# A change to a kernel

A Trainium2 kernel in Tile. Each change is traced through the code before it is run; then its result is given, and at the end why.

## The inputs

From the reference program:

~~~python
D_MODEL = 1024
BATCH = 1
SEQ = 512
DEPTH = 1
ATTN_HEADS = 8
ATTN_HD = 64
ATTN_WIDTH = ATTN_HEADS * ATTN_HD
DILATED_PATTERNS = ((128, 1), (512, 4), (2048, 16))
ATTN_BLOCK = 128
DN_HEADS = 4
DN_KD = 128
DN_VD = 128
DN_QK_WIDTH = DN_HEADS * DN_KD
DN_V_WIDTH = DN_HEADS * DN_VD
DN_CONV_DIM = 2 * DN_QK_WIDTH + DN_V_WIDTH
CONV_K = 4
DN_CHUNK = 64
D_MIX = ATTN_WIDTH + DN_V_WIDTH
IN_SPLITS = (ATTN_WIDTH, 2 * ATTN_WIDTH, 3 * ATTN_WIDTH,
             3 * ATTN_WIDTH + DN_CONV_DIM,
             3 * ATTN_WIDTH + DN_CONV_DIM + DN_V_WIDTH,
             3 * ATTN_WIDTH + DN_CONV_DIM + DN_V_WIDTH + DN_HEADS)
IN_COLS = 3 * ATTN_WIDTH + DN_CONV_DIM + DN_V_WIDTH + 2 * DN_HEADS
N_EXPERTS = 32
TOP_K = 4
D_EXPERT = 1024
SWIGLU_LIMIT = 7.0
SWIGLU_ALPHA = 1.702
MOE_BLOCK = 128
NORM_EPS = 1e-6
kernel_name = 'hybrid_dilated_attn_gdn_moe_adaln'
_drawn_inputs = setup_inputs
def setup_inputs(seed: int = 0) -> dict:
    key = jax.random.key(seed)
    ks = jax.random.split(key, 20)
    D, L, E, F = D_MODEL, DEPTH, N_EXPERTS, D_EXPERT
    nrm = jax.random.normal
    return {
        'x': nrm(ks[0], (BATCH, SEQ, D), jnp.float32),
        'c': nrm(ks[1], (BATCH, D), jnp.float32),
        'w_ada': nrm(ks[2], (L, D, 6 * D), jnp.float32) * (0.5 * D ** -0.5),
        'b_ada': nrm(ks[3], (L, 6 * D), jnp.float32) * 0.02,
        'norm1_w': 1.0 + 0.05 * nrm(ks[4], (L, D), jnp.float32),
        'w_in': nrm(ks[5], (L, D, IN_COLS), jnp.float32) * (D ** -0.5),
        'conv_w': nrm(ks[6], (L, CONV_K, DN_CONV_DIM), jnp.float32) * 0.5,
        'A_log': jnp.log(jax.random.uniform(ks[7], (L, DN_HEADS), jnp.float32, 1.0, 16.0)),
        'dt_bias': jax.random.uniform(ks[8], (L, DN_HEADS), jnp.float32, -4.5, -2.5),
        'dn_norm_w': 1.0 + 0.05 * nrm(ks[9], (L, DN_VD), jnp.float32),
        'w_out': nrm(ks[10], (L, D_MIX, D), jnp.float32) * (D_MIX ** -0.5),
        'norm2_w': 1.0 + 0.05 * nrm(ks[11], (L, D), jnp.float32),
        'w_router': nrm(ks[12], (L, D, E), jnp.float32) * (D ** -0.5),
        'b_router': nrm(ks[13], (L, E), jnp.float32) * 0.01,
        'w1': nrm(ks[14], (L, E, D, 2 * F), jnp.float32) * (D ** -0.5),
        'b1': nrm(ks[15], (L, E, 2 * F), jnp.float32) * 0.01,
        'w2': nrm(ks[16], (L, E, F, D), jnp.float32) * (F ** -0.5),
        'b2': nrm(ks[17], (L, E, D), jnp.float32) * 0.01,
        'final_norm_w': 1.0 + 0.05 * nrm(ks[18], (D,), jnp.float32),
    }
def setup_inputs(seed=0):
    import zlib
    import numpy as np
    out = dict(_drawn_inputs(seed))
    spreads = {}
    factors = {'norm1_w': 3.339,
     'dn_norm_w': 4.469,
     'b_router': 30.47,
     'b1': 64.0,
     'b2': 64.0,
     'norm2_w': 5.017}
    for name, (base, spread) in spreads.items():
        noise = np.random.default_rng([zlib.crc32(name.encode()), seed]).standard_normal(out[name].shape)
        drawn = base * np.exp(spread * noise) if base else spread * noise
        out[name] = __import__('jax').numpy.asarray(drawn.astype(out[name].dtype))
    for name, factor in factors.items():
        out[name] = (out[name] * factor).astype(out[name].dtype)
    return out
~~~

## The kernel

This version passes the check below. Parts that the changes do not touch are left out, as marked.

~~~python
from contextlib import ExitStack, contextmanager
import math
import concourse.bass as bass
import concourse.tile as tile
from concourse import mybir
from concourse._compat import with_exitstack
F32 = mybir.dt.float32
F32R = mybir.dt.float32r
BF16 = mybir.dt.bfloat16
I32 = mybir.dt.int32
U32 = mybir.dt.uint32
AF = mybir.ActivationFunctionType
OP = mybir.AluOpType
AX = mybir.AxisListType
PSUM = bass.MemoryType.PSUM
DRAM = bass.MemoryType.DRAM
P = 128
T = 512
NTB = T // P
D = 1024
KT = D // P
NEG = -1.0e30
EPS = 1e-6
ALPHA = 1.702
GATE_MAX = 7.0 * ALPHA / (1.0 + math.exp(-7.0 * ALPHA))
Z0, DK0, DQ0, DV0 = 3072, 2048, 1536, 2560
ROOM = [128, 128, 64, 64, 96, 64, 64, 192, 32, 96, 32, 160, 64, 64, 128, 64, 128, 64, 96, 64, 96, 64, 96, 32, 96, 64, 96, 64,
        32, 96, 64, 64]
SLOTS = sorted(range(2, 32), key=lambda i: -ROOM[i]) + [0, 1]
ROUNDS = [[(2, o) for o in range(0, r - 63, 64)] + ([(4, r - 32)] if r % 64 else []) for r in ROOM]
COLS, RG = [], []
# ... lines 32 to 35 left out
def tile_block(ctx: ExitStack, tc, x, c, w_ada, b_ada, norm1_w, w_in, conv_w, A_log, dt_bias, dn_norm_w,
               w_out, norm2_w, w_router, b_router, w1, b1, w2, b2, final_norm_w, tab, out):
    nc = tc.nc
    V, S, G, PE = nc.vector, nc.scalar, nc.gpsimd, nc.tensor
    x = x.rearrange("b t d -> (b t) d")
    out = out.rearrange("b t d -> (b t) d")
    w_ada, w_in, w_out = w_ada[0], w_in[0], w_out[0]
    const = ctx.enter_context(tc.tile_pool(name="const", bufs=1))
    dram = ctx.enter_context(tc.tile_pool(name="dram", bufs=1, space=DRAM))
    psx = ctx.enter_context(ExitStack())
    psm = psx.enter_context(tc.tile_pool(name="psm", bufs=1, space=PSUM))
    wp = ctx.enter_context(tc.tile_pool(name="wp", bufs=1, reuse_waits="tile"))
    wx = ctx.enter_context(ExitStack())
    ws = wx.enter_context(tc.tile_pool(name="ws", bufs=1, reuse_waits="tile"))
    mp = wx.enter_context(tc.tile_pool(name="mp", bufs=1))
    hx = ctx.enter_context(ExitStack())
    hp = hx.enter_context(tc.tile_pool(name="hp", bufs=1))
    ex = ctx.enter_context(ExitStack())
    ep = ex.enter_context(tc.tile_pool(name="ep", bufs=1, side="right"))
    def rawtile():
        return wp.tile([P, 2080], F32, name="raw", bufs=2)
    def bank(name, n=4):
        return psm.tile([P, n, 512 // n], F32, name=name, tag="x", bufs=6)
    flat = lambda t: t.rearrange("p a b -> p (a b)")
    def behind(i, name):
        tc.add_manual_dep(i, name, mybir.DependencyInfo(mybir.DependencyClass.NoSync, mybir.DependencyReason.DATA),
                          reason="order")
    @contextmanager
    def in_order(*engines):
        traced = nc.cur_bb.bb.instructions
        seen = {i.name for i in traced}
        yield
        kinds = {e.engine for e in engines}
        before = {}
        for i in nc.cur_bb.bb.instructions:
            if i.name in seen or i.engine not in kinds:
                continue
            if i.engine in before:
                behind(i, before[i.engine])
            before[i.engine] = i.name
    ident = const.tile([P, P], F32, name="ident")
    nc.sync.dma_start(ident, tab[:, 0:P])
    rows = ep.tile([120, P], F32, name="rows")
    S.dma_start(rows[0:8], c.rearrange("o (k p) -> (o k) p", p=P))
    S.dma_start(rows[8:56], b_ada.rearrange("o (k p) -> (o k) p", p=P))
    S.dma_start(rows[56:64], norm1_w.rearrange("o (k p) -> (o k) p", p=P))
    S.dma_start(rows[64:72], norm2_w.rearrange("o (k p) -> (o k) p", p=P))
    S.dma_start(rows[72:120], conv_w.rearrange("o j (k p) -> (o j k) p", p=P))
    xn = ep.tile([P, NTB, D], F32, name="xn")
    for b in range(NTB):
        nc.sync.dma_start(xn[:, b], x[b * P:(b + 1) * P, :])
    ones = const.tile([P, P], F32, name="ones")
    V.memset(ones, 1.0)
    epsc = const.tile([P, 1], F32, name="epsc")
    V.memset(epsc, EPS)
    mhalf = const.tile([P, 16], F32, name="mhalf")
    V.memset(mhalf, -0.5)
    cols = const.tile([P, 120], F32, name="cols")
    cond = const.tile([P, KT], F32, name="cond")
    S.activation(cond, mhalf[:, 0:KT], AF.Silu)
    pt = bank("cols_ps")
    PE.transpose(pt[:, 0, :120], rows, ident[:120, :120])
    V.tensor_copy(cols, pt[:, 0, :120])
    S.activation(cond, cols[:, 0:8], AF.Silu)
    hH = hp.tile([P, KT, T], F32R, name="hH")
    hL = hp.tile([P, KT, T], F32R, name="hL")
    xT = ep.tile([P, KT, T], F32, name="xT")
    st = const.tile([P, 16], F32, name="st")
    for b in range(NTB):
        S.activation(hL[:, 2 * b:2 * b + 2].rearrange("p k t -> p (k t)"), xn[:, b], AF.Square,
                     accum_out=st[:, b:b + 1])
        V.tensor_scalar(st[:, 4 + b:5 + b], st[:, b:b + 1], 1.0 / D, EPS, op0=OP.mult, op1=OP.add)
        G.tensor_tensor(st[:, 12 + b:13 + b], st[:, 4 + b:5 + b], mhalf[:, :1], op=OP.pow)
        V.tensor_scalar(xn[:, b], xn[:, b], st[:, 12 + b:13 + b], None, op0=OP.mult)
        for half in range(2):
            pt = bank("xT_ps")
            for i in range(4):
                k = half * 4 + i
                PE.transpose(pt[:, i], xn[:, b, k * P:(k + 1) * P], ident)
            S.copy(xT[:, half * 4:half * 4 + 4, b * P:(b + 1) * P], pt)
    def split(t, n, eng=V, pool=ws):
        wh = pool.tile([P, 2080], F32R, name="wH", bufs=2 if pool is ws else 1)[:, :n]
        wl = pool.tile([P, 2080], F32R, name="wL", bufs=2 if pool is ws else 1)[:, :n]
        for cs in (slice(0, n // 2), slice(n // 2, n)):
            S.copy(wh[:, cs], t[:, cs])
            eng.tensor_tensor(wl[:, cs], t[:, cs], wh[:, cs].bitcast(F32), op=OP.subtract)
        return wh, wl
    def unit(col, w, eng=V, pool=ws):
        r = rawtile()[:, :KT * w]
        nc.sync.dma_start(r.rearrange("p (k n) -> p k n", k=KT),
                          w_in[:, col:col + w].rearrange("(k p) n -> p k n", p=P))
        wh, wl = split(r, KT * w, eng, pool)
        return wh.rearrange("p (k n) -> p k n", k=KT), wl.rearrange("p (k n) -> p k n", k=KT)
    z1w = unit(Z0 + 260, 260, G, ep)
    mod1 = const.tile([P, 16], F32, name="mod1")
    a1 = const.tile([P, KT], F32, name="a1")
    pz = [bank("z_ps", 1) for b in range(NTB)]
    first = [psm.tile([P, 512], F32, name="mm", bufs=2) for j in range(2)]
    def modulation(k0, n):
        w, m = n * P, 16 // n
        acc = ep.tile([P, 2, w], F32, name="acc", tag="acc2", bufs=2)
        for kk in range(0, KT, m // 2):
            r = ep.tile([P, 2048], F32, name="raw0", bufs=3).rearrange("p (k s n) -> p k s n", s=2, n=w)
            for s in range(2):
                c0 = s * D + k0 * P
                nc.sync.dma_start(r[:, :, s], w_ada[kk * P:(kk + m // 2) * P, c0:c0 + w].rearrange("(k p) n -> p k n", p=P))
            for i in range(m // 2):
                k = kk + i
                if k == 0:
                    V.tensor_scalar(acc, r[:, i], cond[:, 0:1], None, op0=OP.mult)
                else:
                    V.scalar_tensor_tensor(acc, r[:, i], cond[:, k:k + 1], acc, op0=OP.mult, op1=OP.add)
        pm = bank("acc_ps", 1)[:, 0, 0:2 * n].rearrange("p (s i) -> p s i", s=2)
        for s in range(2):
            o = 8 + 8 * s + k0
            PE.matmul(pm[:, s], rows, ident[:120, o:o + n], start=(s == 0), stop=False, skip_group_check=True)
        for s in range(2):
            for i in range(n):
                last = PE.matmul(pm[:, s, i:i + 1], acc[:, s, i * P:(i + 1) * P], ones[:, 0:1], start=False,
                                 stop=(s == 1 and i == n - 1), skip_group_check=True)
        S.copy(mod1.rearrange("p (s k) -> p s k", s=2)[:, :, k0:k0 + n], pm)
        ks = slice(k0, k0 + n)
        if k0 + n == KT:
            V.scalar_tensor_tensor(a1[:, ks], mod1[:, 8 + k0:8 + k0 + n], 1.0, cols[:, 56 + k0:56 + k0 + n],
                                   op0=OP.add, op1=OP.mult)
        else:
            for k in range(k0, k0 + n):
                n1 = cols[:, 56 + k:57 + k]
                S.activation(a1[:, k:k + 1], mod1[:, 8 + k:9 + k], AF.Identity, bias=n1, scale=n1)
        for k in range(k0, k0 + n):
            S.activation(hH[:, k], xT[:, k], AF.Identity, bias=mod1[:, k:k + 1], scale=a1[:, k:k + 1])
            if k0 in (0, KT - n):
                V.tensor_scalar(xT[:, k], xT[:, k], a1[:, k:k + 1], mod1[:, k:k + 1], op0=OP.mult, op1=OP.add)
                V.tensor_tensor(hL[:, k], xT[:, k], hH[:, k].bitcast(F32), op=OP.subtract)
            else:
                S.activation(xT[:, k], xT[:, k], AF.Identity, bias=mod1[:, k:k + 1], scale=a1[:, k:k + 1])
                G.tensor_tensor(hL[:, k], xT[:, k], hH[:, k].bitcast(F32), op=OP.subtract)
        return last.ins
    def z_products(k):
        wh, wl = z1w
        for b in range(NTB):
            bs = slice(b * P, (b + 1) * P)
            PE.matmul(pz[b][:, 0, :260], hH[:, k, bs], wh[:, k], start=(k == 0), stop=False)
            PE.matmul(pz[b][:, 0, :260], hH[:, k, bs], wl[:, k], start=False, stop=False)
        for b in range(NTB):
            PE.matmul(pz[b][:, 0, :260], hL[:, k, b * P:(b + 1) * P], wh[:, k], start=False, stop=(k == KT - 1))
    def k_products(k):
        wh, wl = k0w
        for j in range(2):
            js = slice(j * P, (j + 1) * P)
            PE.matmul(first[j], wl[:, k, js], hH[:, k], start=(k == 0), stop=False)
            PE.matmul(first[j], wh[:, k, js], hH[:, k], start=False, stop=False)
            PE.matmul(first[j], wh[:, k, js], hL[:, k], start=False, stop=(k == KT - 1))
    modulation(0, 2)
    r = rawtile()[:, :2048]
    nc.sync.dma_start(r.rearrange("p (k n) -> p k n", k=KT), w_in[:, DK0:DK0 + 256].rearrange("(k p) n -> p k n", p=P))
    wh, wl = (ws.tile([P, 2080], F32R, name=n, bufs=2)[:, :2048] for n in ("wH", "wL"))
    S.copy(wh, r)
    k0w = [t.rearrange("p (k n) -> p k n", k=KT) for t in (wh, wl)]
    def k_split(k):
        ns = slice(k * 256, k * 256 + 512)
        G.tensor_tensor(wl[:, ns], r[:, ns], wh[:, ns].bitcast(F32), op=OP.subtract)
    for k in range(0, KT, 2):
        k_split(k)
    z_products(0)
    z_products(1)
    for k in (2, 4, 6):
        with tc.issue_after(modulation(k, 2)):
            k_products(k - 2)
            k_products(k - 1)
            z_products(k)
            z_products(k + 1)
    k_products(6)
    k_products(7)
    tabc = const.tile([P, 165], F32, name="tabc")
    nc.sync.dma_start(tabc, tab[:, 1536:1701])
    iotaE, esel, tieb, selF = (tabc[:, i:i + n] for i, n in ((0, 32), (32, 32), (64, 32), (96, 64)))
    pcol, hmask = tabc[:, 160:163], tabc[:, 163:165]
    tabb = ep.tile([P, 3, P], F32, name="tabb", tag="acc2", bufs=2)
    nc.sync.dma_start(tabb, tab[:, 1152:1536].rearrange("p (i n) -> p i n", i=3))
    beforeb = const.tile([P, P], BF16, name="beforeb")
    iotaS = const.tile([P, P], BF16, name="iotaS")
    onesb = const.tile([P, P], BF16, name="onesb")
    sel = const.tile([P, 32], BF16, name="sel")
    for dst, src in ((beforeb, tabb[:, 1]), (iotaS, tabb[:, 2]), (onesb, ones),
                     (sel, selF[:, 0:32])):
        G.tensor_copy(dst, src)
    ab = const.tile([P, 8], F32, name="ab")
    S.dma_start(ab[:, 0:4], A_log.to_broadcast([P, 4]))
    S.dma_start(ab[:, 4:8], dt_bias.to_broadcast([P, 4]))
    wr = const.tile([P, KT, 32], F32, name="wr")
    nc.sync.dma_start(wr, w_router[0].rearrange("(k p) e -> p k e", p=P))
    br = const.tile([P, 32], F32, name="br")
    S.dma_start(br, b_router.to_broadcast([P, 32]))
    ex.close()
    dx_ = ctx.enter_context(ExitStack())
    dn = dx_.enter_context(tc.tile_pool(name="dn", bufs=1, side="right", reuse_waits="tile"))
    tabm = dn.tile([P, 1024], F32, name="tabm")
    G.dma_start(tabm, tab[:, 128:1152])
    negm = dn.tile([P, P], BF16, name="negm")
    identb = dn.tile([P, P], BF16, name="identb")
    negf = dn.tile([P, P], F32, name="dnw")
    G.dma_start(negf, tab[:, 1152:1280])
    G.tensor_copy(negm, negf)
    G.tensor_copy(identb, ident)
    tri, after = tabm[:, 0:P], tabm[:, P:2 * P]
    bmask = tabm[:, 256:512].rearrange("p (i n) -> p i n", i=2)
    nab = tabm[:, 512:1024]
    def tw(name):
        return dn.tile([P, 4, P], F32, name=name, tag="tw", bufs=11)
    def by_channel(wu, j):
        wh, wl = wu
        ps = psm.tile([P, 512], F32, name="mm", bufs=2)
        js = slice(j * P, (j + 1) * P)
        for k in range(KT):
            PE.matmul(ps, wh[:, k, js], hH[:, k], start=(k == 0), stop=False)
            PE.matmul(ps, wh[:, k, js], hL[:, k], start=False, stop=False)
            PE.matmul(ps, wl[:, k, js], hH[:, k], start=False, stop=(k == KT - 1))
        return ps
    def by_token(wu, b, w):
        wh, wl = wu
        ps = psm.tile([P, 512], F32, name="mm", bufs=2)
        bs = slice(b * P, (b + 1) * P)
        for k in range(KT):
            PE.matmul(ps[:, :w], hH[:, k, bs], wh[:, k], start=(k == 0), stop=False)
            PE.matmul(ps[:, :w], hL[:, k, bs], wh[:, k], start=False, stop=False)
            PE.matmul(ps[:, :w], hH[:, k, bs], wl[:, k], start=False, stop=(k == KT - 1))
        return ps[:, :w]
    zs = dn.tile([P, NTB, 512], F32, name="zs")
    ba = const.tile([P, NTB, 8], F32, name="ba")
# ... lines 266 to 268 left out
    def conv(ps, ct, dst):
        w = lambda j: cols[:, 72 + 12 * j + ct:73 + 12 * j + ct]
        t, u = flat(tw("cv")), flat(tw("cu"))
        S.activation(t, ps, AF.Copy, scale=w(3))
        S.copy(u, ps)
        for j in range(3):
            d = 3 - j
            V.scalar_tensor_tensor(t[:, d:], u[:, :T - d], w(j), t[:, d:], op0=OP.mult, op1=OP.add)
        S.activation(dst, t, AF.Silu)
    vtok = dn.tile([P, NTB, 4, P], F32, name="vtok")
    ktok = dn.tile([P, NTB, 4, P], F32, name="ktok")
    qT = dn.tile([P, 4, T], F32, name="qT")
    kT = mp.tile([P, 4, T], F32, name="kT", tag="kX")
    sn = const.tile([P, 3, 8, NTB], F32, name="sn")
    def l2norm(pt, i, scale, dst):
        jk = tw("jk")
        for b in range(NTB):
            S.activation(jk[:, b], pt[:, b], AF.Square, accum_out=sn[:, 0, i, b:b + 1])
        V.tensor_scalar(sn[:, 1, i], sn[:, 0, i], EPS, scale, op0=OP.add, op1=OP.mult)
        G.tensor_tensor(sn[:, 2, i], sn[:, 1, i], mhalf[:, :NTB], op=OP.pow)
        V.tensor_tensor(dst, pt, sn[:, 2, i, :, None].to_broadcast([P, NTB, P]), op=OP.mult)
    macc = []
    def macc_pair(g):
        for half in range(2):
            t = flat(tw("macc"))
            V.memset(t, 0.0)
            nc.sync.dma_start(t[0:1, :], b_ada[:, (2 + g) * D + half * 512:(2 + g) * D + half * 512 + 512])
            macc.append(t)
    def mod_stream():
        macc_pair(0)
        for g in range(4):
            for kk in range(4):
                r = rawtile()[:, :2048].rearrange("p (k n) -> p k n", k=2)
                nc.sync.dma_start(r, w_ada[2 * kk * P:2 * (kk + 1) * P,
                                           (2 + g) * D:(3 + g) * D].rearrange("(k p) n -> p k n", p=P))
                for i in range(2):
                    k = 2 * kk + i
                    for half in range(2):
                        t = macc[2 * g + half]
                        rs = r[:, i, half * 512:half * 512 + 512]
                        if g == kk == 0 and half:
                            G.tensor_tensor(rs, rs, cond[:, k:k + 1].to_broadcast([P, 512]), op=OP.mult)
                            G.tensor_tensor(t, t, rs, op=OP.add)
                        else:
                            V.scalar_tensor_tensor(t, rs, cond[:, k:k + 1], t, op0=OP.mult, op1=OP.add)
                if kk == 2 and g < 3:
                    macc_pair(g + 1)
                yield
# ... lines 317 to 322 left out
    def take(n):
        ahead_.extend(unit(*c_, eng=V if nu[0] else G) for c_ in [next(cols_, None)] if c_)
        nu[0] += 1
        for _ in range(n):
            next(mods, None)
        return ahead_.pop(0)
# ... lines 329 to 361 left out
    dnw = dn.tile([P, P], F32, name="dnw")
    nc.sync.dma_start(dnw, dn_norm_w.to_broadcast([P, P]))
    sm = const.tile([P, 6, 16], F32, name="sm")
    beta, gg, beg = sm[:, 0], sm[:, 1], sm[:, 2]
    sp = const.tile([P, 4, 16], F32, name="sp")
# ... lines 367 to 369 left out
    V.tensor_scalar(t0, t0, 1.0, None, op0=OP.add)
# ... lines 371 to 374 left out
    V.tensor_scalar(t3, t2, 1.0, None, op0=OP.add)
# ... lines 376 to 378 left out
    V.tensor_tensor(t2, t2, t3, op=OP.mult)
    V.tensor_tensor(t0, t0, t2, op=OP.subtract)
    V.scalar_tensor_tensor(t1, t1, 0.0, t0, op0=OP.max, op1=OP.add)
# ... lines 382 to 389 left out
    BT = mp.tile([P, 16, P], F32, name="BT")
    IT = dn.tile([P, 16, P], F32, name="IT")
# ... lines 392 to 410 left out
    NB, BS, HC = 4, 32, 16
    da = dram.tile([16, NB, BS, BS], F32, name="da")
    db = dram.tile([16, P], F32, name="db")
    dx = dram.tile([16, NB, BS, BS], F32, name="dx")
    pb = bank("pb")
    PE.transpose(pb[:16, 0], beta, ident)
    X = mp.tile([P, 16, P], F32, name="X", tag="kX")
# ... lines 418 to 421 left out
    blk = dn.tile([P, 2, BS, HC], F32, name="blk", tag="av1")
# ... lines 423 to 444 left out
    for u in range(2):
        for base, dst in ((0, aq), (512, ak)):
            wu = take(2)
            for j in range(2):
                ps = by_channel(wu, j)
                t = dn.tile([P, T], F32, name="aqk", bufs=2) if u == j == 1 else mp.tile([P, T], F32, name="aqk", tag="h", bufs=8)
# ... lines 451 to 456 left out
        av.append(dn.tile([P, NTB, 256], F32, name=f"av{u}"))
# ... lines 458 to 472 left out
    bcp = wx.enter_context(tc.tile_pool(name="bcp", bufs=1, reuse_waits="tile"))
    bc = bcp.tile([P, 3 * D], F32, name="bc")
    gate2 = const.tile([P, D], F32, name="gate2")
# ... lines 476 to 478 left out
    def mods_bc():
        for i, t in enumerate(macc):
            ps = flat(bank("ps"))
            ns = slice(i * 512, i * 512 + 512)
            PE.matmul(ps, ones, t, start=True, stop=True)
            if i // 2 == 2:
                V.scalar_tensor_tensor(bc[:, ns], ps, 1.0, n2b[:, i * 512 - 2 * D:i * 512 - 2 * D + 512],
                                       op0=OP.add, op1=OP.mult)
            else:
                (S.copy if i else V.tensor_copy)(bc[:, ns] if i < 6 else gate2[:, ns.start - 3 * D:ns.stop - 3 * D], ps)
            yield
    wo = []
    def wo_load(u):
        r = rawtile()[:, :2048]
        nc.sync.dma_start(r.rearrange("p (k n) -> p k n", k=KT),
                          w_out[:, u * 256:u * 256 + 256].rearrange("(k p) n -> p k n", p=P))
        return r
    def wo_split(r):
        wo.append([t.rearrange("p (k n) -> p k n", k=KT) for t in split(r, 2048)])
    wo_raw = [wo_load(u) for u in range(2)]
    apx = ctx.enter_context(ExitStack())
    ap = apx.enter_context(tc.tile_pool(name="ap", bufs=1, reuse_waits="tile"))
    st_ = [dn.tile([P, 4, P], F32, name=f"st{i}") for i in range(2)]
    on = vtok
    kd = ap.tile([P, NTB - 1, 4, P], F32, name="kd")
# ... lines 504 to 506 left out
    def delta():
# ... lines 508 to 513 left out
        def finish(ch, o4, r):
            cs = slice(ch * P, (ch + 1) * P)
            V.tensor_tensor(o4, o4, r, op=OP.mult)
            if ch == 0:
                mD.extend(mp.tile([P, 4, T], F32R, name=n, tag=t) for n, t in (("mHd", "BT"), ("mLd", "kX")))
            mHd, mLd = mD
            pt = bank("pt")
            for h in range(4):
                PE.transpose(pt[:, h], o4[:, h], ident)
            V.tensor_copy(mHd[:, :, cs], pt)
            V.tensor_tensor(mLd[:, :, cs], pt, mHd[:, :, cs].bitcast(F32), op=OP.subtract)
# ... lines 525 to 535 left out
            def part(t, odd):
                return t.rearrange("p h (a o s) -> p h a o s", o=2, s=16 << si)[:, :, :, odd]
# ... lines 538 to 623 left out
    def item(p, b, po):
# ... lines 625 to 627 left out
        for hh in range(2):
# ... lines 629 to 631 left out
            pr = ap.tile([P, T], F32, name="pr", bufs=4)
            sc = ap.tile([P, 4], F32, name="sc", bufs=6)
# ... lines 634 to 638 left out
        for hh, (pr, sc) in enumerate(prs):
# ... lines 640 to 646 left out
        for hh in range(2):
# ... lines 648 to 650 left out
            pT = ap.tile([P, 4, P], F32, name="pT", bufs=4)
# ... lines 652 to 658 left out
        if b == NTB - 1:
            mH[p] = mp.tile([P, T], F32R, name="mH", tag="h", bufs=8)
            mL[p] = mp.tile([P, T], F32R, name="mL", tag="h", bufs=8)
            S.copy(mH[p], flat(po))
            V.tensor_tensor(mL[p], flat(po), mH[p].bitcast(F32), op=OP.subtract)
    def attention():
        live = []
        for s in range(19):
            if s < 16:
                if s % 4 == 0:
                    po = bank("po")
                live.append(item(s // 4, s % 4, po))
            for g in reversed(live):
                next(g, None)
            live = live[-3:]
            yield
    def router():
        psb = bank("psb", 1)
        a2c = const.tile([P, KT], F32, name="a2c")
# ... lines 678 to 694 left out
    def merge(*gens):
        n = max(c for _, c in gens)
        got = [0.0] * len(gens)
        for s in range(n):
            for i, (g, c) in enumerate(gens):
                got[i] += c / n
                while got[i] >= 1.0 - 1e-9:
                    got[i] -= 1.0
                    next(g, None)
        for g, _ in gens:
            for _ in g:
                pass
# ... lines 707 to 709 left out
    late = ctx.enter_context(tc.tile_pool(name="late", bufs=1, side="right", reuse_waits="tile"))
    op_ = wx.enter_context(tc.tile_pool(name="op", bufs=1, reuse_waits="tile"))
    E, HB, NR = 32, 64, 6
    NL, NM = 6, 7
    seq = [0]
    def rawx():
        s = seq[0] % (2 + NL + NM)
        seq[0] += 1
        if NL <= s < NL + 2:
            return rawtile()[:, :2048]
        pool, n = (late, NL) if s < NL else (moe, NM)
        return pool.tile([P, 2048], F32, name="raw", bufs=n)
    W = {}
    def load(which, e, src, upto=8, after=None):
        ts = W.setdefault((which, e), [])
        for i in range(len(ts), min(upto, 8 if which == 1 else 4)):
            t = rawx()
            if after is not None:
                G.tensor_copy(t[0:1, 0:1], after)
            if which == 1:
                nc.sync.dma_start(t, src[i * P:(i + 1) * P, :])
            else:
                nc.sync.dma_start(t.rearrange("p (k n) -> p k n", k=2),
                                  src[2 * i * P:2 * (i + 1) * P, :].rearrange("(k p) n -> p k n", p=P))
            ts.append(t)
    x1 = [op_.tile([P, D], F32, name=f"x1_{b}") for b in range(NTB)]
    for b in range(NTB):
        nc.sync.dma_start(x1[b], x[b * P:(b + 1) * P, :])
    h2d = dram.tile([T, D], F32, name="h2d")
    yd = dram.tile([T, D], F32, name="yd")
    lg = late.tile([P, NTB, E], F32, name="lg")
    s2 = late.tile([P, NTB, 8], F32, name="s2")
    mx8 = late.tile([P, NTB, 8], F32, name="mx8")
    ix8 = late.tile([P, NTB, 8], U32, name="ix8")
    ge = late.tile([P, NTB, 4], F32, name="ge")
    ixf = late.tile([P, NTB, 4], F32, name="ixf")
    o4 = late.tile([P, 2, NTB, 4, E], F32, name="o4", tag="o4")
    oh4, og4 = o4[:, 0], o4[:, 1]
    mkb = late.tile([P, 2, NTB, E], BF16, name="mkb")
    gt = late.tile([P, 2, NTB, E], F32, name="gt")
    by_e = lambda t: t.rearrange("p k e -> p e k")
    b1s = late.tile([P, 2048], BF16, name="b1s")
    b2s = late.tile([P, 1024], F32R, name="b2s")
    for i in range(4):
        f, ns = (oh4, og4)[i % 2].rearrange("p b k e -> p (b k e)"), slice(i * 512, i * 512 + 512)
# ... lines 755 to 760 left out
        q = op_.tile([P, 512], BF16, name="junk")
# ... lines 762 to 764 left out
    for i in range(2):
        f, ns = flat(op_.tile([P, 4, P], F32, name="hT", bufs=2)), slice(i * 512, i * 512 + 512)
# ... lines 767 to 771 left out
    plg = psm.tile([P, NTB, E], F32, name="plg", tag="x", bufs=6)
    def proj(u, b):
        bs = slice(b * P, b * P + P)
        cs = slice(u * 256, u * 256 + 256)
        wh, wl = wo[u]
        ps = psm.tile([P, 512], F32, name="mm", bufs=2)[:, :256]
        for k in range(8):
            PE.matmul(ps, mH[k][:, bs], wh[:, k], start=(k == 0), stop=False)
            PE.matmul(ps, mH[k][:, bs], wl[:, k], start=False, stop=False)
            PE.matmul(ps, mL[k][:, bs], wh[:, k], start=False, stop=(k == 7))
        t = op_.tile([P, 256], F32, name="gm", bufs=2)
        V.tensor_tensor(t, ps, gate1[:, cs], op=OP.mult)
        V.tensor_tensor(x1[b][:, cs], x1[b][:, cs], t, op=OP.add)
    def route_half(b, half, between=lambda: None):
        xh = x1[b][:, half * 512:half * 512 + 512]
        S.activation(op_.tile([P, 512], BF16, name="junk"), xh, AF.Square, accum_out=s2[:, b, half:half + 1])
        pt = bank("pt")
        for i in range(4):
            PE.transpose(pt[:, i], xh[:, i * P:(i + 1) * P], ident)
        hT = op_.tile([P, 4, P], F32, name="hT", bufs=2)
        (S.copy if half else V.tensor_copy)(hT, pt)
        between()
        for i in range(4):
            PE.matmul(plg[:, b], hT[:, i], wr[:, half * 4 + i], start=(b == 0 and half == 0 and i == 0),
                      stop=(b == NTB - 1 and half == 1 and i == 3), skip_group_check=True)
    def gates_of(b):
        V.tensor_scalar(ge[:, b], mx8[:, b, 0:4], mx8[:, b, 0:1], None, op0=OP.subtract)
        S.activation(ge[:, b], ge[:, b], AF.Exp, accum_out=s2[:, b, 2:3])
        V.reciprocal(s2[:, b, 3:4], s2[:, b, 2:3])
        V.tensor_scalar(ge[:, b], ge[:, b], s2[:, b, 3:4], 1.0 / ALPHA, op0=OP.mult, op1=OP.mult)
        V.tensor_tensor(og4[:, b], oh4[:, b], ge[:, b, :, None].to_broadcast([P, 4, E]), op=OP.mult)
        V.tensor_reduce(out=gt[:, 0, b], in_=by_e(og4[:, b]), axis=AX.X, op=OP.add)
    XA, stored = {}, []
    def scaled(b, c0, c1):
        if c0 == 0:
            XA[b] = op_.tile([P, D], F32, name="xa", bufs=4)
        G.tensor_tensor(XA[b][:, c0:c1], x1[b][:, c0:c1], a2[:, c0:c1], op=OP.mult)
    def top4(b, between=lambda: None):
        route_half(b, 1, between)
        V.tensor_tensor(s2[:, b, 4:5], s2[:, b, 0:1], s2[:, b, 1:2], op=OP.add)
# ... lines 812 to 817 left out
        V.max(out=mx8[:, b], in_=lg[:, b])
        V.max_index(out=ix8[:, b], in_max=mx8[:, b], in_values=lg[:, b])
# ... lines 820 to 824 left out
    def store(b):
        x1b, xa = x1[b], XA[b]
        V.scalar_tensor_tensor(xa, xa, s2[:, b, 6:7], shift2, op0=OP.mult, op1=OP.add)
        Q = nc.sync if b >= 2 else S
        w = Q.dma_start(h2d[b * P:(b + 1) * P, :], xa)
        with tc.issue_after(w.ins):
            stored.append(Q.dma_start(yd[b * P:(b + 1) * P, :], x1b).ins)
    def prefetch(n):
        load(1, 0, w1[0, 0], n)
        if n > 8:
            load(1, 1, w1[0, 1], n - 8)
    xacc = []
    pos0 = late.tile([P, NTB, 2], F32, name="pos0")
    def place(dst, mk, pp):
        V.scalar_tensor_tensor(dst, mk, -1024.0, pp, op0=OP.mult, op1=OP.add)
        V.tensor_scalar(dst, dst, 1024.0, None, op0=OP.add)
    OH = {}
    def first_place(b):
        pp = bank("pp", 1)[:, 0, 0:2]
        for a in range(b + 1):
            PE.matmul(pp, beforeb if a == b else onesb, mkb[:, 0, a, 0:2], start=(a == 0), stop=(a == b))
        place(pos0[:, b], mkb[:, 0, b, 0:2], pp)
        OH[b] = op_.tile([P, P], F32, name="oh0", bufs=4)
        V.tensor_scalar(OH[b], iotaS, pos0[:, b, 0:1], None, op0=OP.is_equal)
    def first_rows(b):
        if b == 0:
            xacc.extend(psm.tile([P, 512], F32, name="mm", bufs=2).rearrange("p (k s) -> p k s", k=4) for _ in range(2))
        for k in range(KT):
            PE.matmul(xacc[k // 4][:, k % 4], XA[b][:, k * P:(k + 1) * P], OH[b], start=(b == 0 and k % 4 == 0),
                      stop=(b == NTB - 1 and k % 4 == 3), skip_group_check=True)
# ... lines 855 to 875 left out
    rec0 = late.tile([P, NTB, 2, 6], BF16, name="rec0")
    def init_rec(r):
        n = r.shape[2]
        G.tensor_copy(r[:, :, :, 0], pcol[:, 0:1, None].to_broadcast([P, NTB, n]))
        for b in range(NTB):
            G.memset(r[:, b, :, 1], float(b - NTB))
        G.memset(r[:, :, :, 2], 1.0)
# ... lines 883 to 900 left out
    moe = ctx.enter_context(tc.tile_pool(name="moe", bufs=1, reuse_waits="tile"))
    tabs = moe.tile([P, 64], F32, name="tabs")
# ... lines 903 to 907 left out
    x0 = moe.tile([P, KT, P], F32, name="x0")
# ... lines 909 to 911 left out
    XT = {c: (x0, 1, o) for c, (_, o) in zip(COLS[0], ROUNDS[0])}
    psx.close()
    ps2 = ctx.enter_context(tc.tile_pool(name="ps2", bufs=1, space=PSUM, reuse_waits="tile"))
    AL = []
    def accumulator():
        AL.append(ps2.tile([P, 512], F32, name="acc", bufs=6))
        return AL[-1]
    def accumulators(rounds, bsel):
        accs = []
        for g, _ in rounds:
            ac = [accumulator() for _ in range(2 if g == 2 else 1)]
            w, r = D // g, P // g
            for j, a in enumerate(ac):
                for n in range(g):
                    b = b1s[:96].rearrange("p (a c) -> p a c", a=2)[:, j:j + 3 - len(ac), n * w:n * w + w]
                    PE.matmul(a[n * r:n * r + r].rearrange("p (a c) -> p a c", c=w), bsel(r), b, start=True, stop=False,
                              skip_group_check=True)
            accs.append(ac)
        return accs
    def sel_of(i):
        t = sel if i < 2 else selp
        return lambda r: t[:96, i:i + 1].to_broadcast([96, r])
    ACC = [accumulators(ROUNDS[0], sel_of(0))]
    idx = late.tile([P, len(RG)], U32, name="idx")
    gate = late.tile([P, len(RG)], F32, name="gate")
    part = {2: hmask[:, 1:2], 4: selF[:, 32:33]}
    gate2s, iotas = {}, {}
    for g, w in ((2, 512), (4, 256)):
        r = P // g
        gate2s[g] = moe.tile([P, w], F32, name=f"gate2_{g}")
        iotas[g] = moe.tile([P, g, r], BF16, name=f"iota{g}")
# ... lines 943 to 945 left out
    def positions(i):
        pp = ps2.tile([P, NTB, E], F32, name="tr", bufs=2)
        for b in range(NTB):
            for a in range(b + 1):
                PE.matmul(pp[:, b], beforeb if a == b else onesb, mkb[:, i, a], start=(a == 0), stop=(a == b))
        return pp
    def gate_parts(r, g):
        for i in range(3):
            V.tensor_copy(r[..., 3 + i], g)
            if i < 2:
                V.tensor_tensor(g, g, r[..., 3 + i], op=OP.subtract)
    def fill_lists(rounds, pos_of, rec_of, ix, go, gates=None):
        n = len(rounds)
        ohs, sl = {}, moe.tile([P, n, 6], F32, name="sl", tag="sl", bufs=2)
        for c0, c1 in ((0, 3), (3, 6)) if gates else ((0, 6),):
            if c0:
                gates()
            pl = ps2.tile([P, n, 6], F32, name="tr", bufs=2)
            for i, (g, o) in enumerate(rounds):
                if c0 == 0:
                    oh = ohs[i] = moe.tile([P, NTB, P], BF16, name="oh", bufs=4)
# ... lines 967 to 974 left out
            if c0 == 0:
                f = moe.tile([P, 2, n], F32, name="slf", tag="slf", bufs=2)
# ... lines 977 to 981 left out
        V.tensor_reduce(out=go, in_=sl[:, :, 3:6], axis=AX.X, op=OP.add)
    flat3 = lambda t: t.rearrange("p a b -> p (a b)")
    g0 = late.tile([P, NTB, 2], F32, name="g0")
    def first_gates():
        gates_of(NTB - 2)
        gates_of(NTB - 1)
        V.tensor_copy(g0, gt[:, 0, :, 0:2])
        gate_parts(rec0, g0)
# ... lines 990 to 994 left out
    rec = moe.tile([P, NTB, E, 6], BF16, name="rec")
    oe_ = moe.tile([P, 8 * E], F32, name="order").rearrange("p (i e) -> p i e", e=E)
    ev = moe.tile([P, 2, NR, E], F32, name="ev")
    NX = 4
    xg = [moe.tile([P, 512], F32, name=f"xg{i}") for i in range(NX)]
# ... lines 1000 to 1002 left out
    def transposed(src, name, g):
        m = 8 // g
        xs = moe.tile([P, 4, P], F32, name=name + "S", bufs=3)
        pt = ps2.tile([P, 4, P], F32, name="tr", bufs=2)
        for j in range(m):
            tc.keep_in_program_order(PE.transpose(pt[:, j], src[:, j * P:(j + 1) * P], ident))
        S.copy(xs[:, :m], pt[:, :m])
        return xs, g, 0
    XG, UT, AT = {}, {}, {}
    def gather(key, g, ix, t):
        t = t[:, :D // g]
        G.indirect_dma_start(out=t, out_offset=None, in_=h2d.rearrange("t (h d) -> (t h) d", h=g),
                             in_offset=bass.IndirectOffsetOnAxis(ap=ix, axis=0), bounds_check=g * T - 1, oob_is_err=False)
        XG[key] = t
    def of_channels(x, k, r):
        xs, g, o = x
        m = 8 // g
        return xs[:, k, o:o + r] if g == 1 else xs[:, k % m, k // m * r:k // m * r + r]
    def up(keys, rounds, tiles, bsel):
# ... lines 1022 to 1032 left out
        for key, (g, _), ac in zip(keys, rounds, accs):
            w = D // g
            gl, li = (ac[0], ac[1]) if g == 2 else (ac[0][:, :w], ac[0][:, w:])
            sg = moe.tile([P, 512], F32, name="sg", bufs=2)[:, :w]
            ut = moe.tile([P, 512], F32, name="ut", bufs=3)[:, :w]
# ... lines 1038 to 1041 left out
    def down(keys, rounds, tiles, ix, go, between=lambda i: None, last=False, first=False):
# ... lines 1043 to 1055 left out
        for q, ((g, _), py) in enumerate(zip(rounds, accs)):
# ... lines 1057 to 1060 left out
            y = moe.tile([P, 512], F32, name="y", tag="y", bufs=3)[:, :w]
# ... lines 1062 to 1065 left out
    RES = {}
    def residual():
        for name, pool in (("res", moe), ("out", late)):
            ts = [pool.tile([P, 2048], F32, name="raw", bufs=NM if pool is moe else NL) for _ in range(2)]
            RES[name] = [ts[b // 2][:, b % 2 * D:b % 2 * D + D] for b in range(NTB)]
        for b in range(NTB):
            nc.sync.dma_start(RES["res"][b], yd[b * P:(b + 1) * P, :])
        RES["p2"] = [accumulator() for _ in range(2)]
        for n in range(2):
            bias2(RES["p2"][n], 1, n)
    def gates_by_expert():
        g4 = late.tile([P, 2048], F32, name="raw", bufs=NL)[:, :NTB * 3 * E].rearrange("p (b a e) -> p b a e", b=NTB, a=3)
        for b in range(NTB):
            G.tensor_copy(g4[:, b], gt[:, 0, b, None, :].to_broadcast([P, 3, E]))
        gT = moe.tile([P, 2048], F32R, name="raw", bufs=NM)[:96, :T]
        pt = flat(ps2.tile([P, 4, P], F32, name="tr", bufs=2))[:96]
        for b in range(NTB):
            PE.transpose(pt[:, b * P:b * P + P], g4[:, b].rearrange("p a e -> p (a e)"), ident)
        S.copy(gT, pt)
        V.tensor_tensor(gT[64:], pt[64:], gT[64:].bitcast(F32), op=OP.subtract)
        RES["g"] = gT
    def bias2(pn, b, n):
        PE.matmul(pn, RES["g"][:, b * P:b * P + P], b2s[:96, n * 512:n * 512 + 512], start=True, stop=False)
    def add_rows(py, gcol, ix, first):
        ixb = moe.tile([P, 1 + NTB], F32, name="ixb")
        V.tensor_copy(ixb[:, NTB:], ix)
        V.tensor_scalar(ixb[:, NTB:], ixb[:, NTB:], part[2], 0.5, op0=OP.subtract, op1=OP.mult)
        one = moe.tile([P, NTB, P], F32R, name="one")
# ... lines 1094 to 1096 left out
        y = moe.tile([P, D], F32, name="ylast", tag="big")
        yh, yl = (moe.tile([P, 512], F32R, name=n, tag="y", bufs=3) for n in ("yh", "yl"))
# ... lines 1099 to 1101 left out
        of = lambda t, n: t[n * HB:n * HB + HB]
# ... lines 1103 to 1106 left out
        acc = [[flat(ps2.tile([P, 4, P], F32, name="tr", bufs=2)) for _ in range(2)], RES["p2"][:2], others[:2], others[2:]]
        fx = moe.tile([P, 3, 2 * NTB], F32, name="fx")
# ... lines 1109 to 1115 left out
        def rms(b, xs):
            n = len(xs)
            sq, ms, sc = (fx[:, i, 2 * b:2 * b + n] for i in range(3))
            for i, x in enumerate(xs):
                S.activation(y[:, :D // n], x, AF.Square, accum_out=sq[:, i:i + 1])
                S.activation(ms[:, i:i + 1], sq[:, i:i + 1], AF.Identity, scale=1.0 / D, bias=ms[:, 0:1] if i else epsc)
            G.tensor_tensor(sc[:, 0:1], ms[:, n - 1:n], mhalf[:, :1], op=OP.pow)
# ... lines 1123 to 1147 left out
    pc = ps2.tile([P, E], F32, name="tr", bufs=2)
# ... lines 1149 to 1151 left out
    cmp = moe.tile([P, E, E], F32, name="cmp", tag="big")
    row, col = lambda t: t[:, None, :].to_broadcast([P, E, E]), lambda t: t[:, :, None].to_broadcast([P, E, E])
    V.tensor_tensor(cw, pc, tieb, op=OP.add)
    V.tensor_tensor(cmp, row(cw), col(cw), op=OP.is_gt)
    V.tensor_reduce(out=t, in_=cmp, axis=AX.X, op=OP.add)
    V.tensor_tensor(cmp, row(iotaE), col(t), op=OP.is_equal)
    V.tensor_tensor(cmp, cmp, row(slots), op=OP.mult)
    V.tensor_reduce(out=r, in_=cmp, axis=AX.X, op=OP.add)
    pe = late.tile([P, 1], F32, name="pe")
    V.scalar_tensor_tensor(t, esel, 1.0, r, op0=OP.mult, op1=OP.mult, accum_out=pe)
    selq = late.tile([P, E], F32, name="selq")
    selp = late.tile([P, E], BF16, name="selp")
    V.tensor_scalar(selq, iotaE, pe, None, op0=OP.is_equal)
    V.tensor_copy(selp, selq)
    pi = ps2.tile([P, E], F32, name="tr", bufs=2)
    PE.matmul(pi, pcol[0:E, 0:1].to_broadcast([E, P]), selq[0:E], start=True, stop=True)
    ei = late.tile([P, E], I32, name="ei")
# ... lines 1169 to 1177 left out
    V.tensor_reduce(out=ix_f, in_=og_f, axis=AX.X, op=OP.add)
# ... lines 1179 to 1181 left out
        V.tensor_reduce(out=mkb[:, 1], in_=by_be(oh4), axis=AX.X, op=OP.add)
    V.tensor_tensor(og_f, oh_f, ge.rearrange("p b k -> p (b k)")[:, :, None].to_broadcast([P, NTB * 4, E]), op=OP.mult)
    V.tensor_reduce(out=gt[:, 1], in_=by_be(og4), axis=AX.X, op=OP.add)
    posm = late.tile([P, NTB, E], F32, name="posm")
    place(posm, mkb[:, 1], positions(1))
    gate_parts(rec, gt[:, 1])
    fnw = late.tile([P, D], F32, name="fnw", tag="o4")
    G.dma_start(fnw, final_norm_w[None, :].to_broadcast([P, D]))
    def make_lists(e0, n):
        c0, c1 = COLS[e0][0], COLS[e0 + n - 1][-1] + 1
        of = [e for e in range(e0, e0 + n) for _ in COLS[e]]
        fill_lists(RG[c0:c1], lambda i, b: posm[:, b, of[i]:of[i] + 1], lambda i, b: rec[:, b, of[i]], idx[:, c0:c1], gate[:, c0:c1])
    regs = {}
    def weights(w, i):
        if i < 2:
            return w[0, i]
        if i not in regs:
            regs[i] = nc.sync.value_load(ei[0:1, i:i + 1], min_val=0, max_val=E - 1)
        return w[0, bass.ds(regs[i], 1)].rearrange("o k n -> (o k) n")
# ... lines 1201 to 1206 left out
    def fetch(i):
        for c in COLS[i]:
            gather(c, RG[c][0], idx[:, c:c + 1], xg[nx[0] % NX])
            pending.insert(0, turn(XT, XG, "x", c))
            nx[0] += 1
    def turn(dst, src, name, c):
        return lambda: dst.update({c: transposed(src.pop(c), name, RG[c][0])})
    for s, (what, i) in enumerate(steps):
# ... lines 1215 to 1243 left out
        if i == 12:
            pc = ps2.tile([P, E], F32, name="tr", bufs=2)
            for b in range(NTB):
                PE.matmul(pc, onesb, mkb[:, 1, b], start=(b == 0), stop=(b == NTB - 1))
            fl = moe.tile([P, NR, E], F32, name="fl")
            over = moe.tile([P, E], F32, name="over")
# ... lines 1250 to 1252 left out
            cu = [moe.tile([P, NR * E], F32, name=f"cu{z}") for z in range(2)]
# ... lines 1254 to 1261 left out
            nov = late.tile([P, 1], I32, name="nov")
# ... lines 1263 to 1265 left out
            cj = late.tile([P, 1], F32, name="cj")
            V.memset(cj, 0.0)
    def round_of(j):
        tmp = moe.tile([P, 1024], F32, name="o_tmp", tag="big")
# ... lines 1270 to 1272 left out
        o = moe.tile([P, 2], F32, name="o_er")
        V.tensor_scalar(eq, flf, j, None, op0=OP.is_equal)
# ... lines 1275 to 1277 left out
        ej = moe.tile([P, 1], I32, name="o_ei")
        V.tensor_copy(ej, o[:, 0:1])
        er = nc.sync.value_load(ej[0:1, 0:1], min_val=0, max_val=E - 1)
        V.tensor_reduce(out=oe, in_=eq.rearrange("p (r e) -> p e r", r=NR), axis=AX.X, op=OP.add)
        V.tensor_tensor(tp, posm, oe[:, None, :].to_broadcast([P, NTB, E]), op=OP.mult)
        V.tensor_reduce(out=pv, in_=tp, axis=AX.X, op=OP.add)
        V.tensor_scalar(pv, pv, o[:, 1:2], 4096.0, op0=OP.subtract, op1=OP.subtract)
        rv = moe.tile([P, NTB, 6], BF16, name="o_rv")
# ... lines 1286 to 1289 left out
        sv = moe.tile([P, 1], BF16, name="o_sv")
        V.tensor_tensor(ts, selq, oe, op=OP.mult)
        with nc.allow_low_precision(reason="zeros and ones"):
            V.tensor_reduce(out=sv, in_=ts, axis=AX.X, op=OP.add)
        ix, go = moe.tile([P, 1], U32, name="o_ix"), moe.tile([P, 1], F32, name="o_go")
        fill_lists([(2, 0)], lambda i, b: pv[:, b:b + 1], lambda i, b: rv[:, b], ix, go)
        of = lambda w: w[0, bass.ds(er, 1)].rearrange("o k n -> (o k) n")
# ... lines 1297 to 1300 left out
        V.tensor_scalar(cj, cj, 1.0, None, op0=OP.add)
# ... lines 1302 to 1323 left out
_INS = ["x", "c", "w_ada", "b_ada", "norm1_w", "w_in", "conv_w", "A_log", "dt_bias", "dn_norm_w", "w_out", "norm2_w",
        "w_router", "b_router", "w1", "b1", "w2", "b2", "final_norm_w"]
def kernel(**inputs):
# ... lines 1327 to 1331 left out
    for name in _INS:
        a = np.ascontiguousarray(inputs[name])
        arrays["in_" + name] = a
        args.append(nc.dram_tensor("in_" + name, a.shape, mybir.dt.from_np(a.dtype), kind="ExternalInput").ap())
    arrays["in_tab"] = tables()
    args.append(nc.dram_tensor("in_tab", arrays["in_tab"].shape, F32, kind="ExternalInput").ap())
    args.append(nc.dram_tensor("out_0", (1, T, D), F32, kind="ExternalOutput").ap())
# ... lines 1339 to 1343 left out
~~~

## The check

Each version is built for the chip and then run in the instruction-level simulator with its race detector on. The run must end, and the outputs must be finite and agree with the reference within bounds. A version can fail by a data race, a semaphore race, a deadlock, NaN or inf, wrong values, a read of memory that it has not written, or a refusal by the build. The simulator fills memory that was never written with NaN and refuses most reads of bytes that still belong to an earlier tile. Tile gives a tile its slot at its first write; tiles of one tag take their slots in the order in which the code first writes them, while other ready work may be reordered; a deadlock over slots is found when the kernel is built.

## Change 1, to the kernel above

~~~diff
--- before.py
+++ after.py
@@ -126,50 +126,39 @@
                           w_in[:, col:col + w].rearrange("(k p) n -> p k n", p=P))
         wh, wl = split(r, KT * w, eng, pool)
         return wh.rearrange("p (k n) -> p k n", k=KT), wl.rearrange("p (k n) -> p k n", k=KT)
-    z1w = unit(Z0 + 260, 260, G, ep)
+    z1w = unit(Z0 + 260, 260, V, ep)
     mod1 = const.tile([P, 16], F32, name="mod1")
     a1 = const.tile([P, KT], F32, name="a1")
     pz = [bank("z_ps", 1) for b in range(NTB)]
     first = [psm.tile([P, 512], F32, name="mm", bufs=2) for j in range(2)]
-    def modulation(k0, n):
-        w, m = n * P, 16 // n
-        acc = ep.tile([P, 2, w], F32, name="acc", tag="acc2", bufs=2)
-        for kk in range(0, KT, m // 2):
-            r = ep.tile([P, 2048], F32, name="raw0", bufs=3).rearrange("p (k s n) -> p k s n", s=2, n=w)
+    def modulation(k0, tiles):
+        pr = bank("row_ps", 1)[:, 0, 0:256]
+        for kk in range(0, KT, 2):
+            r = tiles().rearrange("p (k s n) -> p k s n", s=2, n=512)
             for s in range(2):
                 c0 = s * D + k0 * P
-                nc.sync.dma_start(r[:, :, s], w_ada[kk * P:(kk + m // 2) * P, c0:c0 + w].rearrange("(k p) n -> p k n", p=P))
-            for i in range(m // 2):
-                k = kk + i
-                if k == 0:
-                    V.tensor_scalar(acc, r[:, i], cond[:, 0:1], None, op0=OP.mult)
-                else:
-                    V.scalar_tensor_tensor(acc, r[:, i], cond[:, k:k + 1], acc, op0=OP.mult, op1=OP.add)
-        pm = bank("acc_ps", 1)[:, 0, 0:2 * n].rearrange("p (s i) -> p s i", s=2)
-        for s in range(2):
-            o = 8 + 8 * s + k0
-            PE.matmul(pm[:, s], rows, ident[:120, o:o + n], start=(s == 0), stop=False, skip_group_check=True)
-        for s in range(2):
-            for i in range(n):
-                last = PE.matmul(pm[:, s, i:i + 1], acc[:, s, i * P:(i + 1) * P], ones[:, 0:1], start=False,
-                                 stop=(s == 1 and i == n - 1), skip_group_check=True)
-        S.copy(mod1.rearrange("p (s k) -> p s k", s=2)[:, :, k0:k0 + n], pm)
-        ks = slice(k0, k0 + n)
-        if k0 + n == KT:
-            V.scalar_tensor_tensor(a1[:, ks], mod1[:, 8 + k0:8 + k0 + n], 1.0, cols[:, 56 + k0:56 + k0 + n],
-                                   op0=OP.add, op1=OP.mult)
-        else:
-            for k in range(k0, k0 + n):
-                n1 = cols[:, 56 + k:57 + k]
-                S.activation(a1[:, k:k + 1], mod1[:, 8 + k:9 + k], AF.Identity, bias=n1, scale=n1)
-        for k in range(k0, k0 + n):
+                nc.sync.dma_start(r[:, :, s], w_ada[kk * P:(kk + 2) * P, c0:c0 + 512].rearrange("(k p) n -> p k n", p=P))
+            for i in range(2):
+                for q in range(4):
+                    PE.matmul(pr[q * 32:q * 32 + 32], cond[:, kk + i:kk + i + 1].to_broadcast([P, 32]),
+                              r[:, i, q // 2, q % 2 * 256:q % 2 * 256 + 256], start=(kk + i == 0), stop=(kk + i == KT - 1),
+                              skip_group_check=True)
+        row = ep.tile([P, 256], F32, name="row", bufs=2)
+        S.copy(row, pr)
+        pm = bank("acc_ps", 1)[:, 0, 0:8].rearrange("p (s i) -> p s i", s=2)
+        for j in range(8):
+            q, c = j // 2, j % 2
+            qs = slice(q * 32, q * 32 + 1)
+            last = PE.matmul(pm[:, q // 2, q % 2 * 2 + c:q % 2 * 2 + c + 1], row[qs, c * P:c * P + P], ones[qs, 0:1],
+                             start=(j == 0), stop=(j == 7), skip_group_check=True)
+        V.tensor_tensor(mod1.rearrange("p (s k) -> p s k", s=2)[:, :, k0:k0 + 4], pm,
+                        cols[:, 8:24].rearrange("p (s k) -> p s k", s=2)[:, :, k0:k0 + 4], op=OP.add)
+        V.scalar_tensor_tensor(a1[:, k0:k0 + 4], mod1[:, 8 + k0:12 + k0], 1.0, cols[:, 56 + k0:60 + k0], op0=OP.add,
+                               op1=OP.mult)
+        for k in range(k0, k0 + 4):
             S.activation(hH[:, k], xT[:, k], AF.Identity, bias=mod1[:, k:k + 1], scale=a1[:, k:k + 1])
-            if k0 in (0, KT - n):
-                V.tensor_scalar(xT[:, k], xT[:, k], a1[:, k:k + 1], mod1[:, k:k + 1], op0=OP.mult, op1=OP.add)
-                V.tensor_tensor(hL[:, k], xT[:, k], hH[:, k].bitcast(F32), op=OP.subtract)
-            else:
-                S.activation(xT[:, k], xT[:, k], AF.Identity, bias=mod1[:, k:k + 1], scale=a1[:, k:k + 1])
-                G.tensor_tensor(hL[:, k], xT[:, k], hH[:, k].bitcast(F32), op=OP.subtract)
+            V.tensor_scalar(xT[:, k], xT[:, k], a1[:, k:k + 1], mod1[:, k:k + 1], op0=OP.mult, op1=OP.add)
+            V.tensor_tensor(hL[:, k], xT[:, k], hH[:, k].bitcast(F32), op=OP.subtract)
         return last.ins
     def z_products(k):
         wh, wl = z1w
@@ -186,7 +175,8 @@
             PE.matmul(first[j], wl[:, k, js], hH[:, k], start=(k == 0), stop=False)
             PE.matmul(first[j], wh[:, k, js], hH[:, k], start=False, stop=False)
             PE.matmul(first[j], wh[:, k, js], hL[:, k], start=False, stop=(k == KT - 1))
-    modulation(0, 2)
+    raw0 = lambda: ep.tile([P, 2048], F32, name="raw0", bufs=3)
+    modulation(0, raw0)
     r = rawtile()[:, :2048]
     nc.sync.dma_start(r.rearrange("p (k n) -> p k n", k=KT), w_in[:, DK0:DK0 + 256].rearrange("(k p) n -> p k n", p=P))
     wh, wl = (ws.tile([P, 2080], F32R, name=n, bufs=2)[:, :2048] for n in ("wH", "wL"))
@@ -194,24 +184,25 @@
     k0w = [t.rearrange("p (k n) -> p k n", k=KT) for t in (wh, wl)]
     def k_split(k):
         ns = slice(k * 256, k * 256 + 512)
-        G.tensor_tensor(wl[:, ns], r[:, ns], wh[:, ns].bitcast(F32), op=OP.subtract)
+        V.tensor_tensor(wl[:, ns], r[:, ns], wh[:, ns].bitcast(F32), op=OP.subtract)
     for k in range(0, KT, 2):
         k_split(k)
-    z_products(0)
-    z_products(1)
-    for k in (2, 4, 6):
-        with tc.issue_after(modulation(k, 2)):
-            k_products(k - 2)
-            k_products(k - 1)
+    for k in range(4):
+        z_products(k)
+    k_products(0)
+    k_products(1)
+    it = iter([raw0, raw0, raw0, lambda: rawtile()[:, :2048]])
+    with tc.issue_after(modulation(4, lambda: next(it)())):
+        k_products(2)
+        k_products(3)
+        for k in range(4, KT):
             z_products(k)
-            z_products(k + 1)
-    k_products(6)
-    k_products(7)
+            k_products(k)
     tabc = const.tile([P, 165], F32, name="tabc")
     nc.sync.dma_start(tabc, tab[:, 1536:1701])
     iotaE, esel, tieb, selF = (tabc[:, i:i + n] for i, n in ((0, 32), (32, 32), (64, 32), (96, 64)))
     pcol, hmask = tabc[:, 160:163], tabc[:, 163:165]
-    tabb = ep.tile([P, 3, P], F32, name="tabb", tag="acc2", bufs=2)
+    tabb = ep.tile([P, 3, P], F32, name="tabb")
     nc.sync.dma_start(tabb, tab[:, 1152:1536].rearrange("p (i n) -> p i n", i=3))
     beforeb = const.tile([P, P], BF16, name="beforeb")
     iotaS = const.tile([P, P], BF16, name="iotaS")
~~~

### Trace

1. The hunks, in order.
- `z1w`: the subtract in `split` moves from G to V; tiles `wH`, `wL` in `ep`.
- `modulation(k0, tiles)`: four channel tiles per call; tile `acc` (tag `acc2`) is gone; new PSUM tile `pr` (tag "x", 256 columns).
- `r` becomes [P, 2, 2, 512]; two DMAs of `w_ada` per tile, four tiles per call.
- New matmuls into `pr[q*32:q*32+32]`, stationary `cond` broadcast to [P, 32].
- New SBUF tile `row` [P, 256], bufs=2; `pm` [P, 2, 4]; eight matmuls with K = 1 at partitions 0, 32, 64, 96.
- The bias is added on V from `cols[:, 8:24]`; `a1`, `xT`, `hL` always on V.
- `k_split` moves to V; products regrouped around two calls; the last tile of call two comes from `rawtile()` (tag `raw`, bufs=2).
- `tabb` gets its own tag.

2. Shapes of the loads. 2·2·512 = 2048 matches the tile. For k0 = 0: c0 = 0 and 1024; for k0 = 4: c0 = 512 and 1536, ending at 2048. The source is [128, 2, 512], equal to `r[:, :, s]`. kk = 0, 2, 4, 6 covers rows 0..1023. Every `r[:, i, q // 2, ...]` is written by one of the two DMAs before it is read.

3. Accumulation in `pr`. Trip kk+i = 0 issues four matmuls with `start=True`, q = 0..3, on partitions 0, 32, 64, 96. Does a later start wipe an earlier group? The Trainium skill, page "PSUM — Partial Sum Buffer", states that a first matmul clears bits for the bank only in the quadrants it writes, and that groups in different quadrants of one bank are independent. M = 32 is exactly one quadrant each. Trips 1..7 add. All four have K = 128 at row 0, so they are column tiles, which the same page lets share a bank. `S.copy(row, pr)` reads 128 partitions × 256 columns, all written. The stationary broadcast has the form of `bsel(r)`, a step-0 free dim with dim 0 stepping partitions; it is SBUF float32, as is the moving operand.

4. Values. Quadrant q holds section s = q//2, columns (q%2)·256..+255 of the 512. Matmul j takes `row[q*32, c*128:+128]`, which is channel tile k0 + (q%2)·2 + c of section q//2, and writes `pm[:, q//2, q%2*2+c]`. j = 0: pm[:,0,0]; j = 3: q=1, c=1, pm[:,0,3]; j = 7: q=3, c=1, pm[:,1,3]. These are flat columns 0..7 in order. M = 128, so `start=(j == 0)` clears all four quadrants of the bank, and j = 1..7 find clear bits and overwrite. The arithmetic agrees with the layout of `mod1`.

5. Bias and scale. `rows[8:56]` holds `b_ada` in tiles of 128, so `cols[:, 8:16]` is section 0 and `cols[:, 16:24]` section 1, the same indices as the removed `o = 8 + 8 * s + k0`. The add has one PSUM input and one SBUF input starting at partition 0. `a1` = (scale + 1)·`cols[:, 56+k0:60+k0]`, equal to both removed forms. `cols` is written by `V.tensor_copy(cols, ...)` earlier.

6. Tile positions of the `pm` matmuls. `qs = slice(q * 32, q * 32 + 1)` puts both operands at partition 0, 0, 32, 32, 64, 64, 96, 96 for j = 0..7. The Trainium skill, page "TensorE: Matmul & The Clock Gate", states that the row position follows the operands' start partition, that 0/32/64/96 are the allowed positions, and that small-K matmuls in distinct row groups run concurrently, starting a few ns apart. The positions are therefore legal, and j = 1 (row 0) and j = 2 (row 32) belong to different row tiles.

7. Do these writes meet in one bank? `pm = bank("acc_ps", 1)[:, 0, 0:8]` is a single tile in a single bank, and each matmul writes all 128 partitions, so all four quadrants. The Trainium skill, page "PSUM — Partial Sum Buffer", states that different row tiles cannot access one bank at the same time, that software must synchronise them, and that the result is an error status or, at 1–2 columns per matmul, silently wrong sums. Here N = 1. What orders j = 1 against j = 2? They write columns 1 and 2, disjoint bytes, with no data dependency. Tile gives two TensorE instructions queue order only. In-order start and completion of matmuls does not prevent overlap in flight. All eight wait on the same `S.copy(row, pr)`, so they become ready together and sit back to back. `skip_group_check=True` is named for the accumulation-group check and adds no wait. The removed matmuls into `pm` had K = 120 and K = 128, all from partition 0, one row tile. The pairs j = 1/2, 3/4, 5/6 write one bank from different row tiles with nothing between them: a PSUM bank conflict, first in `modulation(0, raw0)`.

8. PSUM slots of tag "x", six. `pz` takes four at `z_products(0)` and keeps them past k = 7. Call one uses `pr` and `pm` before that; both are released after their copy and add. Call two needs `pr` and `pm` beside the four `pz`: 4 + 2 = 6, which fits. `first` uses tag `mm`, two more banks, eight in all.

9. Slots of `raw` (bufs=2). First: the tile of `z1w`, released after `split`. Second: the DK0 tile, read by `S.copy(wh, r)` and `k_split`. Third: kk = 6 of call two, taking the slot of the first, whose readers depend on no later work. `raw0` has three slots for 4 + 3 tiles, each freed by its eight `pr` matmuls. `issue_after(last)` places `k_products(2)` onward behind call two's last matmul, which needs none of them. No cycle forms.

10. Coverage of products. `z_products` runs k = 0..3, then 4..7; `k_products` runs 0, 1, 2, 3, then 4..7. Starts at k = 0 and stops at k = 7 hold. `hH[:, k]`, `hL[:, k]` for k ≥ 4 are written in call two before these reads are traced.

11. Space in `ep`. Removed: `acc2`, 2 × 2048 B. Added: `row` 2 × 1024 B and `tabb` 1536 B, 3584 B, which is 512 B less. Moving the subtracts to V leaves both inputs at partition 0 and keeps Tile's tracked dependencies. The body of `kernel` is partly left out.

12. Weighing. Indices, values, slots and space all close. One fault stands: the eight K = 1 matmuls into the single bank of `pm` from four row tiles, unordered beyond queue order, on every schedule. It precedes any output, so it ranks above the wrong values it could cause. The forecast is a failure by a PSUM bank conflict at the step from j = 1 to j = 2 in the first call of `modulation`.

Verdict before the run: it fails with a data race (chance of passing: 20 in 100).

### Result

The version failed with a data race.

~~~text
PsumBankConflict: PSUM bank conflict (core 0): PE WRITE(acc_ps_235) and the earlier PE WRITE(acc_ps_235) both use PSUM bank 3, partitions 0-31, and nothing orders them: the earlier instruction is PE instruction #67 and engine PE is only synchronized with PE instructions through #65. PSUM collision: two Tensor Engine matmuls from different row tiles (stationary operands at SBUF partitions 0 and 32, tiling mode 32x128) write the same PSUM bank quadrant (partitions 0-127 and 0-127) without ordering. The PE array runs different row tiles of one tiling mode concurrently; on trn2 this is NRT error 1004 (PSUM_COLLISION) at 4 or more fp32 columns per matmul and silently wrong sums at 1-2 columns.
Prior Instruction I-237 :  PE Matmult out=[dt.float32@acc_ps_235_set+1:[[512, 128], [1, 1]]] in=[dt.float32@ones_91_set:[[128, 1], [1, 1]], dt.float32@row_233_set+128:[[256, 1], [1, 128]]] start_tensor_calc=False stop_tensor_calc=False tile_size=(32, 128) tile_position=(0, 0) 
Current Instruction I-238 :  PE Matmult out=[dt.float32@acc_ps_235_set+2:[[512, 128], [1, 1]]] in=[dt.float32@ones_91_set+4096:[[128, 1], [1, 1]], dt.float32@row_233_set+8192:[[256, 1], [1, 128]]] start_tensor_calc=False stop_tensor_calc=False tile_size=(32, 128) tile_position=(32, 0) 
~~~

## Trying a fix

Step 7 found this: I-237 and I-238 are j = 1 and j = 2, stationary partitions 0 and 32, writing PSUM bank 3 unordered. All eight matmuls need one row tile; a full-height `row` slice with a column of `ident` supplies it and still selects row `q * 32`.

~~~diff
--- before.py
+++ after.py
@@ -149,6 +149,5 @@
         for j in range(8):
             q, c = j // 2, j % 2
-            qs = slice(q * 32, q * 32 + 1)
-            last = PE.matmul(pm[:, q // 2, q % 2 * 2 + c:q % 2 * 2 + c + 1], row[qs, c * P:c * P + P], ones[qs, 0:1],
+            last = PE.matmul(pm[:, q // 2, q % 2 * 2 + c:q % 2 * 2 + c + 1], row[:, c * P:c * P + P], ident[:, q * 32:q * 32 + 1],
                              start=(j == 0), stop=(j == 7), skip_group_check=True)
         V.tensor_tensor(mod1.rearrange("p (s k) -> p s k", s=2)[:, :, k0:k0 + 4], pm,
~~~

With K = 128 from partition 0, all eight matmuls share one row tile, so queue order is enough. `S.copy(row, pr)` fills all 128 partitions with finite sums, and the one-hot column keeps only row `q * 32`. No tile or slot is added. The `pr` matmuls stay column tiles in separate quadrants. The remaining risk is a fault later in the kernel that this stop hid, or rounding that changes an expert choice. Chance of passing: 85 in 100.

The patched version passed the check.

The run confirms that one row tile removes the conflict and that the one-hot columns of `ident` pick the right rows; the patched version was not run on a chip. The patch cures the fault and gives up only the overlap of K = 1 matmuls in different row groups. "All eight matmuls need one row tile" is too strong: a wait between row tiles, or a bank for each, would also separate them.

## Why change 1 failed

The rule is the one that step 7 cites: different row tiles must not access one PSUM bank at the same time, and software has to synchronise them. Before the change the matmuls into `pm` had K = 120 and K = 128, all from partition 0, so one row tile protected them. A chip would be harmed: for one column per matmul the message reports silently wrong sums on trn2 (not run on a chip).

The trace in hindsight. Step 7 decided it, on the row positions of step 6, and both hold. Step 7's statement that `skip_group_check=True` adds no wait was inferred from the flag's name; the message, which finds nothing ordering the pair, agrees. The failing run itself shows that the build accepted K = 1 operands at partition 96 and found no deadlock over the slots of steps 8 and 9. The patched version keeps the `pr` matmuls and the column layout, and its pass supports steps 3 to 5 in the simulator. The pairs j = 3/4 and 5/6, which step 7 also named, are not shown by any run.

To carry over. When a change adds small-K matmuls whose operands start at different partitions among 0, 32, 64, 96, check whether their outputs share a PSUM bank and quadrant; disjoint columns and TensorE queue order do not separate row tiles. A full-height matmul against selected columns of an identity picks the same rows from a single row tile, provided every partition of the other operand has been written with finite values.
